# Two fused transformer blocks with product-key expert lookup and gated feed-forward

A Trainium2 kernel in Tile, and a series of changes to it. Each change is traced through the code, then its result is given.

The kernel runs two transformer blocks over 256 tokens of width 1024, with the activations kept in large SBUF tiles that pass from use to use by tag, one slot per tag. Weight blocks stream in through `Weights`: DMAs fill a ring of seven raw buffers, most blocks are split into a high and a low part, and `mm3` combines the parts in three TensorE matmuls that accumulate in PSUM. ScalarE and VectorE evacuate PSUM, while generators driven by `Steps` interleave attention, query and top-k work with the main loops. The expert phase has 33 passes of eight steps; GpSimd gathers u and v rows by index, VectorE forms the dot products, and TensorE adds the weighted v rows one pass later. Tracked reads and writes order the engines, and a tile's slot passes on once its last reader is done.

## The inputs

The reference program's inputs, by name, type and shape:

~~~text
x: float32 [1, 256, 1024]
c: float32 [1, 1024]
w_ada: float32 [1, 1024, 6144]
b_ada: float32 [1, 6144]
norm_mix_g: float32 [1, 1024]
w_in: float32 [1, 1024, 4096]
pool_w: float32 [1, 4, 128, 128]
pool_scale: float32 [1, 512]
w_branch_pool: float32 [1, 512, 1024]
w_branch_attn: float32 [1, 512, 1024]
w_out: float32 [1, 1024, 1024]
norm_ffn_g: float32 [1, 1024]
peer_wq: float32 [1, 1024, 2048]
peer_sub_keys: float32 [1, 8, 2, 128, 128]
peer_u: float32 [1, 16384, 1024]
peer_v: float32 [1, 16384, 1024]
norm_final_g: float32 [1024]
w_in_2: float32 [1, 1024, 3080]
b_forget_2: float32 [1, 8]
rel_bias_2: float32 [1, 8, 257]
w_out_2: float32 [1, 1024, 1024]
ln1_g_2: float32 [1, 1024]
ln1_b_2: float32 [1, 1024]
w_up_2: float32 [1, 1024, 5632]
conv_w_2: float32 [1, 3, 5632]
conv_b_2: float32 [1, 5632]
w_down_2: float32 [1, 2816, 1024]
ln2_g_2: float32 [1, 1024]
ln2_b_2: float32 [1, 1024]
~~~

## The kernel

This version passes the check below. Parts that the changes do not touch are left out, as marked.

~~~python
from contextlib import ExitStack
import concourse.bass as bass
import concourse.tile as tile
from concourse import mybir
from concourse._compat import with_exitstack
F32 = mybir.dt.float32
F32R = mybir.dt.float32r
I32 = mybir.dt.int32
U32 = mybir.dt.uint32
AF = mybir.ActivationFunctionType
OP = mybir.AluOpType
AX = mybir.AxisListType
T, D = 256, 1024
KC = D // 128
NKEY = 128
NH, K = 8, 16
BIG = 1e30
EPS = 1e-6
LN_EPS = 1e-5
ALPHA = 2.0 ** 0.25
D_FF = 2816
FC = D_FF // 128
class Weights:
    def __init__(self, nc, pool, blocks, raw_ahead, split_ahead):
        self.nc, self.pool, self.blocks = nc, pool, blocks
        self.raw_ahead, self.split_ahead = raw_ahead, split_ahead
        self.raw, self.parts, self.ring, self.n_raw, self.n_split = {}, {}, set(), 0, 0
        self.limit, self.queue = len(blocks), nc.sync
    def _tile(self, i, tag, dt, bufs):
        a, b = self.blocks[i][1]
        t = self.pool.tile([128, 1056], dt, tag=tag, name=tag, bufs=bufs)
        return t[:, :a * b].rearrange("p (a b) -> p a b", a=a)
# ... lines 33 to 43 left out
    def place(self, i, t):
        a, b = self.blocks[i][1]
        self.raw[i] = t[:, :a * b].rearrange("p (a b) -> p a b", a=a)
        self.queue.dma_start(self.raw[i], self.blocks[i][0])
    def prefetch(self, upto=None):
        upto = min(len(self.blocks) if upto is None else upto, self.limit)
        while self.n_raw < upto and (self.n_raw in self.raw or len(self.ring) < self.raw_ahead):
            i = self.n_raw
            if i not in self.raw:
                self.raw[i] = self._tile(i, "raw", F32, self.raw_ahead)
                self.queue.dma_start(self.raw[i], self.blocks[i][0])
                self.ring.add(i)
            self.n_raw += 1
    def ensure(self, first, upto):
        self.ring = {i for i in self.ring if i >= first}
        self.prefetch()
        while self.n_split < min(upto, self.n_raw):
            self._split(self.n_split)
            self.n_split += 1
            self.prefetch()
    def get(self, i, ahead=None):
        self.ensure(i, i + (ahead or self.split_ahead))
        return self.parts.pop(i)
class Steps:
    def __init__(self, *gens):
        self.gens = list(gens)
    def run(self, n=1):
        for _ in range(n):
            while self.gens:
                try:
                    next(self.gens[0])
                    break
                except StopIteration:
                    self.gens.pop(0)
    def drain(self):
        while self.gens:
            self.run()
@with_exitstack
def fused_blocks_kernel(ctx: ExitStack, tc: tile.TileContext, a, out: bass.AP):
    nc = tc.nc
    ctx.enter_context(tc.manual_schedule())
    const = ctx.enter_context(tc.tile_pool(name="const", bufs=1))
    big = ctx.enter_context(tc.tile_pool(name="big", bufs=1))
    wpool = ctx.enter_context(tc.tile_pool(name="wpool", bufs=1))
    ps = ctx.enter_context(tc.tile_pool(name="ps", bufs=1, space=bass.MemoryType.PSUM))
    def slot(tag, name, dt=F32):
        return big.tile([128, 2048], dt, tag=tag, name=name)
    def slot3(tag, name, a_, dt=F32):
        return slot(tag, name, dt).rearrange("p (a b) -> p a b", a=a_)
    def mm_tile(name="mm"):
        return ps.tile([128, 512], F32, tag="mm", name=name, bufs=2)
    def aux_tile(name="aux"):
        return ps.tile([128, 512], F32, tag="aux", name=name, bufs=2)
    def mm3(o, lh, ll, rh, rl, first, last):
        nc.tensor.matmul(o, lh, rh, start=first, stop=False)
        nc.tensor.matmul(o, lh, rl, start=False, stop=False)
        nc.tensor.matmul(o, ll, rh, start=False, stop=last)
    def split(hi, lo, src):
        nc.scalar.copy(hi, src)
        nc.vector.tensor_tensor(lo, src, hi.bitcast(F32), op=OP.subtract)
    blocks, W = [], {}
    def block(src, shape, do_split=True):
        blocks.append((src, shape, do_split))
        return len(blocks) - 1
    def cols(key, w, c0, n):
        src = w[:, c0:c0 + n].rearrange("(k p) f -> p k f", p=128)
        W[key] = [block(src[:, k:k + 4], (4, n)) for k in range(0, w.shape[0] // 128, 4)]
    def add_dot(n):
        W["dot", n] = block(a["w_ada_t"][n * 128:(n + 1) * 128].rearrange("p (o f) -> p o f", o=1), (1, 1024), False)
    def add_ada(g, kc, half):
        c0 = g * 2048 + half * 1024
        W["ada", g, kc, half] = block(a["w_ada"][0][kc * 128:(kc + 1) * 128, c0:c0 + 1024]
                                      .rearrange("p (o f) -> p o f", o=2), (2, 512), False)
    def in_block(j, g):
        src = a["w_in"][0][g * 512:(g + 1) * 512, j * 256:(j + 1) * 256].rearrange("(k p) f -> p k f", p=128)
        W.setdefault(("in", j), []).append(block(src, (4, 256)))
    FIRST = (2, 3, 4, 5)
# ... lines 121 to 135 left out
    for j in range(4):
        cols(("out", j), a["w_out"][0], j * 256, 256)
    for j in range(8):
        cols(("wq", j), a["peer_wq"][0], j * 256, 256)
    in2_order = [1544, 2056, 2568, 1800, 2312, 2824, 256, 768, 1280, 0, 512, 1024]
    for c0 in in2_order:
        cols(("in2", c0), a["w_in_2"][0], c0, 264 if c0 == 1280 else 256)
    w_out2 = a["w_out_2"][0].rearrange("(k p) f -> p k f", p=128)
    for g in (1, 0):
        for j in range(4):
            W["out2", g, j] = block(w_out2[:, 4 * g:4 * g + 4, j * 256:(j + 1) * 256], (4, 256))
    w_up, w_down = a["w_up_2"][0], a["w_down_2"][0]
    for j in range(FC // 2 + 1):
        if j < FC // 2:
            cols(("up", j, 0), w_up, j * 256, 256)
            cols(("up", j, 1), w_up, D_FF + j * 256, 256)
        if j > 0:
            for kc in (2 * j - 2, 2 * j - 1):
                W["down", kc] = block(w_down[kc * 128:(kc + 1) * 128].rearrange("p (o f) -> p o f", o=1), (1, 1024))
    ws = Weights(nc, wpool, blocks, 7, 4)
    side, ada_side = [Steps()], [Steps()]
    def ends(outs, i, kc, n):
        return kc == 0 and i == 0, kc == n - 1 and i == len(outs) - 1
    def token_major(key, acts, outs, steps=(1, 1), shared=True):
        n = len(W[key]) * 4
        for g, i in enumerate(W[key]):
            w = ws.get(i)
            for t, o in enumerate(outs):
                ts = slice(t * 128, (t + 1) * 128)
                for k in range(4):
                    kc = 4 * g + k
                    h, l = acts(kc)
                    mm3(o, h[:, ts], l[:, ts], w[0][:, k, :], w[1][:, k, :], *(ends(outs, t, kc, n) if shared else (kc == 0, kc == n - 1)))
            ada_side[0].run()
            side[0].run(steps[g])
    def feature_major(key, acts, outs, steps=(1, 1)):
        n = len(W[key]) * 4
        for g, i in enumerate(W[key]):
            w = ws.get(i)
            for f, o in enumerate(outs):
                fs = slice(f * 128, (f + 1) * 128)
                for k in range(4):
                    kc = 4 * g + k
                    h, l = acts(kc)
                    mm3(o, w[0][:, k, fs], w[1][:, k, fs], h, l, *ends(outs, f, kc, n))
            ada_side[0].run()
            side[0].run(steps[g])
    def parts(hi, lo):
        return lambda kc: (hi[:, kc, :], lo[:, kc, :])
    def halves(o):
        return [o[:, 0:256], o[:, 256:512]]
    def pair3(o):
        return o.rearrange("p (c t) -> p c t", c=2)
    c_col = const.tile([128, 2, KC], F32, name="c_col")
# ... lines 190 to 195 left out
    vcol = const.tile([128, 76], F32, name="vcol")
    nc.sync.dma_start(vcol, a["cols1"])
    ws.prefetch(6)
    ident = const.tile([128, 128], F32, name="ident")
    nc.scalar.dma_start(ident, a["ident"])
    es = ExitStack()
    tmp = es.enter_context(tc.tile_pool(name="tmp1", bufs=2))
    pp = es.enter_context(tc.tile_pool(name="pp1", bufs=1, space=bass.MemoryType.PSUM))
    ones = const.tile([128, 128], F32, name="ones")
    nc.vector.memset(ones, 1.0)
    eps_t = const.tile([128, 2], F32, name="eps_t")
# ... lines 207 to 211 left out
    G_MIX, P_SCALE, G_FFN, G_FIN = 48, 56, 60, 68
    modc = const.tile([128, 48], F32, name="modc")
    def square_sums(o, sq, dcs):
        for dc in dcs:
            for t in range(2):
                nc.tensor.matmul(o[:, t:t + 1], sq[:, dc, t * 128:(t + 1) * 128], ones[:, 0:1],
                                 start=dc == 0 and t == 0, stop=dc == KC - 1 and t == 1)
    def rstd_rows(o, rstd):
        nc.scalar.activation(rstd, o[:, 0:2], AF.Sqrt, bias=eps_t[:, 0:1], scale=1.0 / D)
        nc.vector.reciprocal(rstd, rstd)
        rows = o[:, 128:384]
        for t in range(2):
            nc.tensor.matmul(rows[:, t * 128:(t + 1) * 128], rstd[:, t:t + 1].to_broadcast([128, 128]), ident,
                             start=t == 0, stop=t == 1)
        return rows
    def softmax(tmp, neg):
        mn = tmp.tile([128, 2], F32, tag="mn", name="mn")
        sm = tmp.tile([128, 2], F32, tag="sm", name="sm")
        p = tmp.tile([128, 384], F32, tag="p", name="p", bufs=3)
# ... lines 231 to 240 left out
    def attention(pp, tmp, qT, kT, v, logits, y_hi, y_lo, heads=range(8)):
        p, pts, yp = {}, {}, {}
        for i in range(8 + 3):
            if 0 <= i - 2 < 8:
                h = heads[i - 2]
                pt = pp.tile([128, 384], F32, tag="s", name="pt", bufs=2)
                for n in range(3):
                    nc.tensor.transpose(pt[:, n * 128:(n + 1) * 128], p[h][:, n * 128:(n + 1) * 128], ident)
                pts[h] = tmp.tile([128, 384], F32, tag="pts", name="pts")
                nc.scalar.copy(pts[h], pt)
            if 0 <= i - 3 < 8:
                h = heads[i - 3]
                c, b = h // 2, 64 * (h % 2)
                if b == 0:
                    yp[c] = pp.tile([128, 256], F32, tag="y", name="yp", bufs=1)
# ... lines 256 to 262 left out
            if i < 8:
                h = heads[i]
                c, b = h // 2, 64 * (h % 2)
                sc = pp.tile([128, 384], F32, tag="s", name="sc", bufs=2)
# ... lines 267 to 272 left out
                neg = tmp.tile([128, 384], F32, tag="neg", name="neg")
# ... lines 274 to 277 left out
    rstd = const.tile([128, 2], F32, name="rstd")
    nc.scalar.activation(sq, xT, AF.Square)
    xn = slot3("F", "xn", KC)
    def mod_dot(n):
        w = ws.get(W["dot", n], 1)
        nc.vector.scalar_tensor_tensor(ada_out, w[:, 0], 1.0, c_all, op0=OP.mult, op1=OP.mult, accum_out=modc[:, n:n + 1])
    mod_row = {}
    def modulation():
        for g in (1, 2):
            mp = pp.tile([128, 512], F32, tag="o", name="mp")
            for kc in range(KC):
                for half in range(2):
# ... lines 290 to 294 left out
                    if (kc, half) == (KC - 1, 1):
                        mod_row[g] = tmp.tile([128, 512], F32, tag="modrow", name="modrow", bufs=1)
# ... lines 297 to 300 left out
    def mod_columns(g):
        mt = aux_tile("mt")
        for b in range(4):
            nc.tensor.transpose(mt[:, b * 128:(b + 1) * 128], mod_row[g][:, b * 128:(b + 1) * 128], ident)
        v = mt.rearrange("p (b j r) -> p j b r", b=4, j=4)[:, :, :, 0]
        s = slice(16 * g, 16 * g + 16)
        nc.vector.tensor_tensor(modc[:, s].rearrange("p (j b) -> p j b", j=4), v,
                                vcol[:, s].rearrange("p (j b) -> p j b", j=4), op=OP.add)
    A1 = const.tile([128, KC], F32, name="A1")
    def subtract(lo, full, hi):
        nc.vector.tensor_tensor(lo, full, hi.bitcast(F32), op=OP.subtract)
    def affine_split(his, los, fulls, srcs, scales, biases, between=None):
        last = None
        for hi, lo, f, src, scale, bias in zip(his, los, fulls, srcs, scales, biases):
            nc.scalar.activation(hi, src, AF.Identity, bias=bias, scale=scale)
            nc.vector.tensor_scalar(f, src, scale, bias, op0=OP.mult, op1=OP.add)
            if last:
                subtract(*last)
            last = (lo, f, hi)
            if between:
                next(between, None)
        subtract(*last)
    def blocks_of(t):
        return [t[:, kc, :] for kc in range(KC)]
    def columns(t, c0=0):
        return [t[:, c0 + kc:c0 + kc + 1] for kc in range(KC)]
    hh, hl = slot3("C", "hh", KC, F32R), slot3("D", "hl", KC, F32R)
    full = (tmp.tile([128, 256], F32, tag="mtmp", name="mtmp", bufs=3) for _ in range(KC))
# ... lines 329 to 333 left out
    qk_ps = [mm_tile(), mm_tile()] + [pp.tile([128, 512], F32, tag=tag, name="qk_ps") for tag in ("o", "y")]
    raws = {}
    def rope(j):
        rp = aux_tile("rp")
        nc.tensor.matmul(rp, rot, raws[j], start=True, stop=True)
        t = tmp.tile([128, 2, 256], F32, tag="rtmp", name="rtmp")
        nc.vector.tensor_tensor(t, pair3(rp), cs[:, 1:2, :].to_broadcast([128, 2, 256]), op=OP.mult)
        dst = qk[:, 2 * (j - 2):2 * (j - 2) + 2, :]
        nc.vector.tensor_tensor(dst, pair3(raws[j]), cs[:, 0:1, :].to_broadcast([128, 2, 256]), op=OP.mult)
        nc.vector.tensor_tensor(dst, dst, t, op=OP.add)
    for g in range(2):
        ks = slice(4 * g, 4 * g + 4)
        for kc in range(4 * g, 4 * g + 4):
            mod_dot(8 + kc)
            mod_dot(kc)
            if kc == 2:
                sq_ps = aux_tile()
                square_sums(sq_ps, sq, range(KC))
                rs = rstd_rows(sq_ps, rstd)
            if kc in (3, 4):
                nc.vector.tensor_tensor(xn[:, ks], xT[:, ks], rs[:, None, :].to_broadcast([128, 4, 256]), op=OP.mult)
        for c0 in (4 * g, 8 + 4 * g):
            nc.vector.tensor_tensor(modc[:, c0:c0 + 4], modc[:, c0:c0 + 4], vcol[:, c0:c0 + 4], op=OP.add)
        nc.vector.scalar_tensor_tensor(A1[:, ks], modc[:, 8 + 4 * g:12 + 4 * g], 1.0,
                                       vcol[:, G_MIX + 4 * g:G_MIX + 4 * g + 4], op0=OP.add, op1=OP.mult)
        affine_split(blocks_of(hh)[ks], blocks_of(hl)[ks], full, blocks_of(xn)[ks], columns(A1)[ks], columns(modc)[ks],
                     (ws.ensure(W["in", FIRST[0]][g], W["in", FIRST[0]][g] + n) for n in (0, 1, 1, 2)))
        if g == 0:
            rot = tmp.tile([128, 128], F32, name="rot", bufs=1)
            nc.scalar.dma_start(rot, a["rot"])
            cs = tmp.tile([128, 2, 256], F32, name="cs", bufs=1)
            nc.scalar.dma_start(cs, a["rope"])
        for j, o in zip(FIRST, qk_ps):
            w = ws.get(W["in", j][g])
            for f, of in enumerate(halves(o)):
                fs = slice(f * 128, (f + 1) * 128)
                for k in range(4):
                    kc = 4 * g + k
                    mm3(of, w[0][:, k, fs], w[1][:, k, fs], *h_parts(kc), *ends(halves(o), f, kc, KC))
            if g == 1:
                if j > FIRST[0]:
                    rope(j - 1)
                raws[j] = tmp.tile([128, 512], F32, tag="qraw", name="qraw")
                nc.scalar.activation(raws[j], o, AF.Copy, scale=-0.125 if j < 4 else 1.0)
    rope(FIRST[-1])
    cmask = const.tile([128, 384], F32, name="cmask")
    nc.sync.dma_start(cmask, a["cmask"])
    band = slot("K", "band")[:, :1536].rearrange("p (g f) -> p g f", g=4)
    nc.sync.dma_start(band, a["band"])
    pw = tmp.tile([128, 4, 128], F32, name="pw", bufs=1)
    nc.sync.dma_start(pw, a["pool_w"][0].rearrange("g i o -> i g o"))
    keyT = slot3("L", "keyT", 16)
    nc.sync.dma_start(keyT, a["keys_t"])
    nc.vector.tensor_tensor(c_col[:, 0], c_col[:, 0], c_col[:, 1], op=OP.mult)
    c_rep = const.tile([128, KC, 32], F32, name="c_rep")
    nc.vector.tensor_copy(c_rep, c_col[:, 0, :, None].to_broadcast([128, KC, 32]))
    ada_side[0] = Steps(modulation())
    def token_block(j, dst):
        o = mm_tile()
        token_major(("in", j), h_parts, halves(o))
        c0 = (j % 2) * 256
        nc.scalar.copy(dst[:, :, c0:c0 + 256], pair3(o))
    token_block(6, vtok)
    token_block(7, vtok)
    class CausalLogits:
        add = None
        @staticmethod
        def finish(h, neg, sc):
            nc.vector.tensor_tensor(neg, sc, cmask, op=OP.add)
    def two_parts(tag, name):
        t = slot3(tag, name, 8, F32R)
        return t[:, 0:4, :], t[:, 4:8, :]
    yh, yl = two_parts("I", "y_moba")
    poh, pol = two_parts("J", "y_pool")
    def pool_steps():
        df = {}
        for i in range(5):
            if i > 0:
# ... lines 412 to 414 left out
                m = tmp.tile([128, 256], F32, tag="pm", name="pm")
                nc.scalar.activation(m, o[:, :256], AF.Copy, scale=vcol[:, P_SCALE + g:P_SCALE + g + 1])
                split(poh[:, g, :], pol[:, g, :], m)
            if i < 4:
                gs = slice(i * 128, (i + 1) * 128)
                o = aux_tile("pl")
                nc.tensor.matmul(o[:, 0:256], utok[:, 0, gs], band[:, i, 0:256], start=True, stop=False)
                nc.tensor.matmul(o[:, 128:256], utok[:, 1, gs], band[:, i, 256:384], start=False, stop=True)
                df[i] = tmp.tile([128, 256], F32, tag="df", name="df")
                nc.scalar.copy(df[i], o[:, :256])
            yield
    side[0] = Steps(attention(pp, tmp, qT, kT, vtok, CausalLogits, yh, yl), pool_steps())
    token_block(0, utok)
    token_block(1, utok)
    gate = [slot3("E", "gate_p", KC), slot3("F", "gate_a", KC)]
    for j in range(8, 16):
        o = mm_tile()
        feature_major(("in", j), h_parts, halves(o))
        fc, b = (2 * (j - 8)) % 8, (j - 8) // 4
        if j == 11:
            nc.scalar.activation(gate[0][:, 0:6], gate[0][:, 0:6], AF.Sigmoid)
        nc.scalar.activation(gate[b][:, fc:fc + 2, :], pair3(o), AF.Copy if j < 11 else AF.Sigmoid)
    side[0].drain()
    warm = const.tile([128, 1], F32, name="warm")
    nc.scalar.activation(warm, eps_t[:, 0:1], AF.Sqrt)
    mh, ml = slot3("C", "mh", KC, F32R), slot3("D", "ml", KC, F32R)
    for j in range(4):
        m = []
        for n, (key, y) in enumerate((("bp", parts(poh, pol)), ("ba", parts(yh, yl)))):
            o = mm_tile()
            feature_major((key, j), y, halves(o))
            t = tmp.tile([128, 2, 256], F32, tag=f"m{n}", name=f"m{n}")
            nc.vector.tensor_tensor(t, pair3(o), gate[n][:, 2 * j:2 * j + 2], op=OP.mult)
            m.append(t)
        nc.vector.tensor_tensor(m[0], m[0], m[1], op=OP.add)
        split(mh[:, 2 * j:2 * j + 2, :], ml[:, 2 * j:2 * j + 2, :], m[0])
    mod_columns(2)
    A2 = const.tile([128, KC], F32, name="A2")
    nc.vector.scalar_tensor_tensor(A2, modc[:, 32:40], 1.0, vcol[:, G_FFN:G_FFN + 8], op0=OP.add, op1=OP.mult)
    sq2 = slot3("E", "sq2", KC)
    xa = slot3("A", "xa", KC)
    sq_ps = pp.tile([128, 512], F32, tag="y", name="sq_ps2")
    for j in range(4):
        o = mm_tile()
        feature_major(("out", j), parts(mh, ml), halves(o))
        if j:
            square_sums(sq_ps, sq2, (2 * j - 2, 2 * j - 1))
        for f in range(2):
            dc = 2 * j + f
            nc.vector.scalar_tensor_tensor(xT[:, dc, :], o[:, f * 256:(f + 1) * 256], modc[:, 16 + dc:17 + dc],
                                           xT[:, dc, :], op0=OP.mult, op1=OP.add)
            nc.scalar.activation(sq2[:, dc, :], xT[:, dc, :], AF.Square)
            nc.scalar.activation(xa[:, dc, :], xT[:, dc, :], AF.Copy, scale=A2[:, dc:dc + 1])
    square_sums(sq_ps, sq2, (6, 7))
    rs = rstd_rows(sq_ps, rstd)
    h2h, h2l = slot3("C", "h2h", KC, F32R), slot3("D", "h2l", KC, F32R)
    h2T = slot3("F", "h2T", KC)
    rs_sb = tmp.tile([128, 256], F32, name="rs_sb", bufs=1)
    nc.scalar.copy(rs_sb, rs)
    shift2 = columns(modc, 24)
    def h2_rest(kc):
        nc.vector.scalar_tensor_tensor(h2l[:, kc, :], xa[:, kc, :], shift2[kc], h2h[:, kc, :].bitcast(F32),
                                       op0=OP.add, op1=OP.subtract)
    for kc in (2, 4, 6):
        nc.gpsimd.tensor_tensor(xa[:, kc, :], xa[:, kc, :], rs_sb, op=OP.mult)
    for kc in range(KC):
        if kc not in (2, 4, 6):
            nc.vector.tensor_tensor(xa[:, kc, :], xa[:, kc, :], rs, op=OP.mult)
        nc.scalar.activation(h2h[:, kc, :], xa[:, kc, :], AF.Identity, bias=shift2[kc])
        if kc:
            h2_rest(kc - 1)
    h2_rest(KC - 1)
    for kc in range(KC):
        nc.scalar.activation(h2T[:, kc, :], xa[:, kc, :], AF.Identity, bias=shift2[kc])
    es.close()
    es = ExitStack()
    pp = es.enter_context(tc.tile_pool(name="pp2", bufs=1, space=bass.MemoryType.PSUM))
    kp = es.enter_context(tc.tile_pool(name="kp", bufs=2))
    iota16 = const.tile([128, 16], F32, name="iota16")
    nc.gpsimd.iota(iota16, pattern=[[1, 16]], base=0, channel_multiplier=0, allow_small_or_imprecise_dtypes=True)
    scores, experts, gsm = {}, {}, {}
    def queries(h):
        o = mm_tile()
        for g, i in enumerate(W["wq", h]):
            w = ws.get(i)
            for f in range(2):
                fs = slice(f * 128, (f + 1) * 128)
                for k in range(4):
                    kc = 4 * g + k
                    mm3(o[:, f * 256:(f + 1) * 256], w[0][:, k, fs], w[1][:, k, fs], h2h[:, kc, :], h2l[:, kc, :],
                        kc == 0 and f == 0, kc == KC - 1 and f == 1)
            if g == 0:
                yield
        qv = kp.tile([128, 512], F32, tag="qv", name="qv")
        nc.scalar.copy(qv, o)
        yield
        sp = aux_tile("sp")
        for t in range(2):
            for f in range(2):
                nc.tensor.matmul(sp[:, (2 * t + f) * 128:(2 * t + f + 1) * 128],
                                 qv[:, f * 256 + t * 128:f * 256 + t * 128 + 128], keyT[:, 2 * h + f, :],
                                 start=True, stop=True)
        scores[h] = kp.tile([128, 4, 128], F32, tag="scores", name="scores", bufs=8)
        nc.scalar.copy(scores[h], sp.rearrange("p (a b) -> p a b", a=4))
        yield
    def top16(vals, idx, src, scratch):
        nc.vector.max(vals[:, 0:8], src)
        nc.vector.max_index(idx[:, 0:8], vals[:, 0:8], src)
        yield
        nc.vector.match_replace(scratch, vals[:, 0:8], src, -3e38)
        nc.vector.max(vals[:, 8:16], scratch)
        nc.vector.max_index(idx[:, 8:16], vals[:, 8:16], scratch)
        yield
    def topk(t, h):
        s = scores[h][:, 2 * t:2 * t + 2]
        sv = kp.tile([128, 2, K], F32, tag="sv", name="sv")
        si = kp.tile([128, 2, K], U32, tag="si", name="si")
        cv = kp.tile([128, K], F32, tag="cv", name="cv")
        ci = kp.tile([128, K], U32, tag="ci", name="ci")
        scr = kp.tile([128, 256], F32, tag="scr", name="scr", bufs=1)
        for i in range(2):
            yield from top16(sv[:, i], si[:, i], s[:, i], scr[:, :128])
        cand = kp.tile([128, K, K], F32, tag="cand", name="cand", bufs=1)
        nc.vector.tensor_tensor(cand, sv[:, 0, :, None].to_broadcast([128, K, K]),
                                sv[:, 1, None, :].to_broadcast([128, K, K]), op=OP.add)
        flat = cand.rearrange("p a b -> p (a b)")
        sif = kp.tile([128, 2, K], F32, tag="sif", name="sif")
        nc.vector.tensor_copy(sif, si)
        rc = kp.tile([128, 2, K], U32, tag="rc", name="rc")
        rcf = kp.tile([128, 2, K], F32, tag="rcf", name="rcf")
        sel = kp.tile([128, 2, K], F32, tag="sel", name="sel")
        ex = kp.tile([128, K], I32, tag="ex", name="ex", bufs=3)
        experts[t, h] = ex
        def select(k0, n):
            ks = slice(k0, k0 + n)
            nc.vector.tensor_single_scalar(rc[:, 0, ks], ci[:, ks], 4, op=OP.logical_shift_right)
            nc.vector.tensor_single_scalar(rc[:, 1, ks], ci[:, ks], 15, op=OP.bitwise_and)
            nc.vector.tensor_copy(rcf[:, :, ks], rc[:, :, ks])
            yield
            for f in range(2):
                eq = kp.tile([128, K, K], F32, tag="eq", name="eq", bufs=1)
                e = eq[:, 0:n]
                nc.vector.tensor_tensor(e, rcf[:, f, ks, None].to_broadcast([128, n, K]),
                                        iota16[:, None, :].to_broadcast([128, n, K]), op=OP.is_equal)
                nc.vector.tensor_tensor(e, e, sif[:, f, None, :].to_broadcast([128, n, K]), op=OP.mult)
                nc.vector.tensor_reduce(sel[:, f, ks], e, axis=AX.X, op=OP.add)
                yield
            nc.vector.scalar_tensor_tensor(ex[:, ks], sel[:, 0, ks], float(NKEY), sel[:, 1, ks], op0=OP.mult, op1=OP.add)
        best = top16(cv, ci, flat, scr)
        if (t, h) == (0, 0):
            next(best)
            yield from select(0, 8)
            yield
            yield from best
            yield from select(8, 8)
        else:
            yield from best
            yield from select(0, 16)
        ng = kp.tile([128, 1], F32, tag="ng", name="ng")
        nc.vector.tensor_single_scalar(ng, cv[:, 0:1], -1.0, op=OP.mult)
        g = kp.tile([128, K], F32, tag="g", name="g", bufs=3)
        sm = kp.tile([128, 1], F32, tag="gs", name="gs")
        nc.scalar.activation(g, cv, AF.Exp, bias=ng, accum_out=sm)
        nc.vector.reciprocal(sm, sm)
        nc.vector.tensor_scalar(g, g, sm, None, op0=OP.mult)
        gsm[t, h] = g
        yield
    def token_rows(o, src, t, c0, n):
        for i in range(n):
            nc.tensor.transpose(o[:, i * 128:(i + 1) * 128], src[:, c0 + i, t * 128:(t + 1) * 128], ident)
    tags = {"u": ["E", "H", "I"], "v": ["J", "G", "A"]}
    tables = {"u": a["peer_u"][0], "v": a["peer_v"][0]}
    counts, rows = {"u": 0, "v": 0}, {}
    def gather(kind, unit, k):
        if k % 2 == 0:
            rows[kind] = slot3(tags[kind][counts[kind] % 3], kind + "rows", 2)
            counts[kind] += 1
        g = rows[kind][:, k % 2, :]
        nc.gpsimd.indirect_dma_start(out=g, out_offset=None, in_=tables[kind],
                                     in_offset=bass.IndirectOffsetOnAxis(ap=experts[unit][:, k:k + 1], axis=0))
        return g
    gates = slot3("K", "gates", 2)
    gate2, gfin = gates[:, 0], gates[:, 1]
    st = const.tile([128, 4], F32, name="st")
    def finish_tile(t, acc):
        y = slot3("F", "y_peer", 2)
        for n in range(2):
            s = slice(n * 512, (n + 1) * 512)
            x1 = aux_tile()
            token_rows(x1, xT, t, 4 * n, 4)
            nc.vector.tensor_tensor(y[:, 0, s], acc[:, s], gate2[:, s], op=OP.mult)
            nc.vector.tensor_tensor(y[:, 1, s], y[:, 0, s], x1, op=OP.add)
            nc.scalar.activation(y[:, 0, s], y[:, 1, s], AF.Square, accum_out=st[:, n:n + 1])
        nc.vector.tensor_tensor(st[:, 2:3], st[:, 0:1], st[:, 1:2], op=OP.add)
        nc.scalar.activation(st[:, 3:4], st[:, 2:3], AF.Sqrt, bias=eps_t[:, 0:1], scale=1.0 / D)
        nc.vector.reciprocal(st[:, 3:4], st[:, 3:4])
        for n in range(2):
            s = slice(n * 512, (n + 1) * 512)
            nc.vector.scalar_tensor_tensor(xin[:, t, s], y[:, 1, s], st[:, 3:4], gfin[:, s], op0=OP.mult, op1=OP.mult)
            o = aux_tile()
            for i in range(4):
                nc.tensor.transpose(o[:, i * 128:(i + 1) * 128], xin[:, t, (4 * n + i) * 128:(4 * n + i + 1) * 128], ident)
            o4 = o.rearrange("p (a b) -> p a b", a=4)
            hi, lo = (p[:, 4 * n:4 * n + 4, t * 128:(t + 1) * 128] for p in (xh, xl))
            split(hi, lo, o4)
    Steps(queries(0)).drain()
    h2rows = pp.tile([128, 1024], F32, tag="h2", name="h2rows")
    token_rows(h2rows, h2T, 0, 0, KC)
    next_topk = Steps(topk(0, 0), topk(0, 1))
    next_topk.run(8)
    dot = kp.tile([128, 1024], F32, tag="dot", name="dot", bufs=1)
    more_queries = Steps(queries(1))
    units = [(t, h) for t in range(2) for h in range(NH)]
    HK = K // 2
    runs = [(unit, half) for unit in units for half in range(2)]
    wgts = {}
    act = None
    for n, run in enumerate(runs + [None]):
        prev = runs[n - 1] if n else None
        if run:
            unit, half = run
            after = units[n // 2 + 1] if n // 2 + 1 < len(units) else None
            if half == 0:
                act = kp.tile([128, K], F32, tag="act", name="act")
                if after and n:
                    next_topk = Steps(topk(*after))
                if n // 2 + 2 < NH:
                    more_queries.gens.append(queries(n // 2 + 2))
            if run == ((1, 0), 0):
                h2rows = pp.tile([128, 1024], F32, tag="h2", name="h2rows")
                token_rows(h2rows, h2T, 1, 0, KC)
        if n == 12:
            xin = slot3("L", "xin", 2)
            nc.sync.dma_start(gfin, a["norm_final_g"][None, :].to_broadcast([128, D]))
            for c in range(0, KC, 4):
                o = aux_tile()
                for i in range(4):
                    nc.tensor.transpose(o[:, i * 128:(i + 1) * 128],
                                        modc[:, 40 + c + i:41 + c + i].to_broadcast([128, 128]), ident)
                nc.scalar.copy(gate2[:, c * 128:(c + 4) * 128], o)
        if prev and prev[0][1] == 0 and prev[1] == 0:
            acc = pp.tile([128, 1024], F32, tag="acc", name="acc")
        for k in range(HK):
            if run:
                u = gather("u", unit, half * HK + k)
            if prev:
                v = gather("v", prev[0], prev[1] * HK + k)
            if run:
                nc.vector.scalar_tensor_tensor(dot, u, 1.0, h2rows, op0=OP.mult, op1=OP.mult,
                                               accum_out=act[:, half * HK + k:half * HK + k + 1])
            if n == 0 and k < 3:
                more_queries.run()
            elif k in (3, 6):
                more_queries.run()
            next_topk.run(2 if n == 1 else 1)
            if prev:
                dg = kp.tile([128, 128], F32, tag="dg", name="dg", bufs=3)
                nc.scalar.activation(dg, ident, AF.Copy, scale=wgts[prev][:, k:k + 1])
                for c in range(2):
                    s = slice(c * 512, (c + 1) * 512)
                    nc.tensor.matmul(acc[:, s], dg, v[:, s], start=prev == ((prev[0][0], 0), 0) and k == 0,
                                     stop=prev == ((prev[0][0], NH - 1), 1) and k == HK - 1)
        if run:
            if half == 1:
                next_topk.drain()
            w = kp.tile([128, HK], F32, tag="wgt", name="wgt")
            ks = slice(half * HK, (half + 1) * HK)
            nc.scalar.activation(w, act[:, ks], AF.Gelu)
            nc.vector.tensor_tensor(w, w, gsm[unit][:, ks], op=OP.mult)
            wgts[run] = w
        if n == len(runs) - 1:
            nc.scalar.activation(warm, eps_t[:, 0:1], AF.Sqrt)
        if prev and prev[0][1] == NH - 1 and prev[1] == 1:
            if prev[0][0] == 0:
                xh, xl = slot3("C", "xh", KC, F32R), slot3("D", "xl", KC, F32R)
            finish_tile(prev[0][0], acc)
    es.close()
    es = ExitStack()
    pp = es.enter_context(tc.tile_pool(name="pp3", bufs=1, space=bass.MemoryType.PSUM))
    fp = es.enter_context(tc.tile_pool(name="fp", bufs=2))
    def to_features(src, hi, lo, scale, bias):
        tiles = [mm_tile(), aux_tile(), mm_tile(), aux_tile()]
        for kc in range(KC):
            for t in range(2):
                nc.tensor.transpose(tiles[kc // 2][:, (kc % 2) * 256 + t * 128:(kc % 2) * 256 + (t + 1) * 128],
                                    src[:, t, kc * 128:(kc + 1) * 128], ident)
        full = (fp.tile([128, 256], F32, tag="feat", name="feat", bufs=3) for _ in range(KC))
        affine_split(blocks_of(hi), blocks_of(lo), full, [o for t in tiles for o in halves(t)], columns(scale),
                     columns(bias))
# ... lines 704 to 706 left out
    tri = fp.tile([128, 128], F32, name="tri", bufs=1)
    nc.sync.dma_start(tri, a["tri"])
    bfg = fp.tile([128, 8], F32, name="bfg", bufs=1)
    nc.sync.dma_start(bfg, a["b_forget_2"].to_broadcast([128, 8]))
    col2 = const.tile([128, 192], F32, name="col2")
# ... lines 712 to 720 left out
    ftok = fp.tile([128, 2, 8], F32, name="ftok", bufs=1)
    lf = fp.tile([128, 2, 8], F32, name="lf", bufs=1)
    ncum = fp.tile([128, 2, 8], F32, name="ncum", bufs=1)
    x_parts = parts(xh, xl)
    def features2(c0, dst, scale, steps=(0, 0)):
        o = mm_tile()
        feature_major(("in2", c0), x_parts, halves(o), steps)
        nc.scalar.activation(dst, pair3(o), AF.Copy, scale=scale)
    def tokens2(c0, dst, steps=(0, 0)):
        o = mm_tile()
        token_major(("in2", c0), x_parts, halves(o), steps)
        nc.scalar.copy(dst, pair3(o))
# ... lines 733 to 744 left out
        def finish(h, neg, sc):
            for i, s in enumerate((slice(0, 128), slice(128, 384))):
                nc.vector.scalar_tensor_tensor(neg[:, s], sc[:, s], ncum[:, i, h:h + 1], cmask[:, s],
                                               op0=OP.add, op1=OP.add)
# ... lines 749 to 751 left out
        def finish(h, neg, sc):
            nc.vector.tensor_tensor(neg, sc, biases[h // 4][:, h % 4], op=OP.subtract)
            nc.vector.memset(neg[0:64, 64:128], BIG)
            nc.vector.memset(neg[0:64, 320:384], BIG)
# ... lines 756 to 769 left out
    sp_ = fp.tile([128, 2, 8], F32, name="sp_", bufs=1)
# ... lines 771 to 777 left out
    def cum_steps():
        o = aux_tile()
        nc.tensor.matmul(o[:, 0:8], tri, lf[:, 0], start=True, stop=True)
        nc.tensor.matmul(o[:, 8:16], ones, lf[:, 0], start=True, stop=False)
        nc.tensor.matmul(o[:, 8:16], tri, lf[:, 1], start=False, stop=True)
        nc.scalar.activation(ncum, o[:, 0:16].rearrange("p (t h) -> p t h", t=2), AF.Copy, scale=-1.0)
        yield
# ... lines 785 to 790 left out
    def out2(g, j, y, order=(0, 1, 2, 3)):
        w = ws.get(W["out2", g, j])
        for t in range(2):
            ts = slice(t * 128, (t + 1) * 128)
            for k in order:
                h, l = y(k)
                mm3(mixed[j][:, t * 256:(t + 1) * 256], h[:, ts], l[:, ts], w[0][:, k, :], w[1][:, k, :],
                    g == 1 and k == order[0] and t == 0, g == 0 and k == order[-1] and t == 1)
# ... lines 799 to 806 left out
    def row_stats(fp, bs):
        mv = fp.tile([128, 4], F32, tag="mv", name="mv")
        nc.vector.bn_aggr(mv[:, 0:2], bs.rearrange("p a b -> p (a b)"))
        nc.scalar.activation(mv[:, 2:3], mv[:, 1:2], AF.Sqrt, bias=eps_t[:, 1:2])
        nc.vector.reciprocal(mv[:, 2:3], mv[:, 2:3])
        nc.vector.scalar_tensor_tensor(mv[:, 3:4], mv[:, 0:1], -1.0, mv[:, 2:3], op0=OP.mult, op1=OP.mult)
        return mv
    def gain_bias(x, gb):
        nc.vector.tensor_tensor(x, x, gb[:, 0], op=OP.mult)
        nc.vector.tensor_tensor(x, x, gb[:, 1], op=OP.add)
    r1 = slot3("E", "r1", 2)
    bs = fp.tile([128, 2, 4, 6], F32, name="bs", bufs=1)
# ... lines 819 to 836 left out
    pp = es.enter_context(tc.tile_pool(name="pp4", bufs=1, space=bass.MemoryType.PSUM))
    fp = es.enter_context(tc.tile_pool(name="fp4", bufs=2))
    down = [pp.tile([128, 1024], F32, tag=f"down{t}", name=f"down{t}") for t in range(2)]
    def conv(o, c, tag):
        u = fp.tile([128, 2, 256], F32, tag=tag, name=tag)
# ... lines 842 to 851 left out
    def down_proj(kc, w, tiles=(0, 1)):
        yh_, yl_ = y[kc // 2]
        for t in tiles:
            ts = slice((kc % 2) * 256 + t * 128, (kc % 2) * 256 + (t + 1) * 128)
            for n in range(2):
                ns = slice(n * 512, (n + 1) * 512)
                mm3(down[t][:, ns], yh_[:, ts], yl_[:, ts], w[0][:, 0, ns], w[1][:, 0, ns], kc == 0, kc == FC - 1)
    for j in range(FC // 2 + 1):
# ... lines 860 to 874 left out
        if j < FC // 2:
            nc.scalar.activation(us[1], us[1], AF.Gelu_apprx_tanh)
            nc.vector.tensor_tensor(us[0], us[0], us[1], op=OP.mult)
            y[j] = [fp.tile([128, 512], F32R, tag=n, name=n) for n in ("yh", "yl")]
            split(*y[j], us[0].rearrange("p a b -> p (a b)"))
    o_ap = out[0].rearrange("(t p) d -> p t d", p=128)
    r2 = slot3("E", "r2", 2)
    bs = fp.tile([128, 2, 2, 6], F32, name="bs", bufs=1)
    nc.scalar.activation(warm, eps_t[:, 0:1], AF.Sqrt)
    for t in range(2):
        for n in range(2):
            s = slice(n * 512, (n + 1) * 512)
            nc.vector.scalar_tensor_tensor(r2[:, t, s], xm[:, t, s], ALPHA, down[t][:, s], op0=OP.mult, op1=OP.add)
            nc.vector.bn_stats(bs[:, t, n], r2[:, t, s])
        mv = row_stats(fp, bs[:, t])
        for n in range(2):
            s = slice(n * 512, (n + 1) * 512)
            nc.vector.scalar_tensor_tensor(r2[:, t, s], r2[:, t, s], mv[:, 0:1], lnp[1][:, 0, s],
                                           op0=OP.subtract, op1=OP.mult)
            nc.vector.scalar_tensor_tensor(r2[:, t, s], r2[:, t, s], mv[:, 2:3], lnp[1][:, 1, s],
                                           op0=OP.mult, op1=OP.add)
            nc.sync.dma_start(o_ap[:, t, s], r2[:, t, s])
    es.close()
_NAMES = ["c", "w_ada", "w_in", "pool_w", "w_branch_pool", "w_branch_attn", "w_out", "peer_wq", "peer_u", "peer_v", "norm_final_g", "w_in_2", "b_forget_2", "w_out_2", "ln1_g_2", "ln1_b_2", "w_up_2",
          "w_down_2", "ln2_g_2", "ln2_b_2"]
def _constants(np):
    c = {"ident": np.eye(128, dtype=np.float32)}
    rot = np.zeros((128, 128), np.float32)
    for b in (0, 64):
        for i in range(8):
            rot[b + 8 + i, b + i] = -1.0
            rot[b + i, b + 8 + i] = 1.0
    c["rot"] = rot
    half = 8
    inv = np.float32(500000.0) ** (-np.arange(half, dtype=np.float32) / np.float32(half))
    ang = np.arange(T, dtype=np.float32)[:, None] * inv[None, :].astype(np.float32)
    rope = np.zeros((128, 2, T), np.float32)
    rope[:, 0] = 1.0
    for b in (0, 64):
        for i in range(16):
            rope[b + i, 0] = np.cos(ang[:, i % 8])
            rope[b + i, 1] = np.sin(ang[:, i % 8])
    c["rope"] = rope
    q, k = np.arange(128)[:, None], np.arange(128)[None, :]
    m = np.where(k <= q, 0.0, BIG).astype(np.float32)
    c["cmask"] = np.concatenate([m, np.zeros((128, 128), np.float32), m], axis=1)
    c["tri"] = (q <= k).astype(np.float32)
    band = np.zeros((128, 4, 384), np.float32)
    for g, w in enumerate((2, 4, 8, 16)):
        full = np.zeros((T, T), np.float32)
        for t in range(T):
            lo = max(t + 1 - w, 0)
            full[lo:t + 1, t] = np.float32(1.0) / np.float32(min(t + 1, w))
            full[t, t] -= np.float32(1.0)
        band[:, g, 0:256] = full[0:128]
        band[:, g, 256:384] = full[128:256, 128:256]
    c["band"] = band
    return c
def kernel(**inputs):
# ... lines 934 to 954 left out
    aps = {n: nc.dram_tensor(f"in_{n}_dram", v.shape, _mybir.dt.from_np(v.dtype), kind="ExternalInput").ap()
           for n, v in arrays.items()}
    o = nc.dram_tensor("out_0_dram", (1, T, D), _mybir.dt.from_np(np.dtype("float32")), kind="ExternalOutput").ap()
# ... lines 958 to 962 left out
~~~

## The check

Each version is built for the chip and then run in the instruction-level simulator with its race detector on. The run must end, and the outputs must be finite and agree with the reference within bounds. A version can fail by a data race (a PSUM bank conflict among them), a semaphore race, a deadlock, NaN or inf, wrong values, a read of memory that it has not written, or a refusal by the build. The simulator fills memory that was never written with NaN and refuses most reads of bytes that still belong to an earlier tile. Tile gives a tile its slot at its first write; tiles of one tag take their slots in the order in which the code first writes them, while other ready work may be reordered; a deadlock over slots is found when the kernel is built.

## Change 1, to the kernel above

~~~diff
--- before.py
+++ after.py
@@ -90,8 +90,11 @@
         return big.tile([128, 2048], dt, tag=tag, name=name)
     def slot3(tag, name, a_, dt=F32):
         return slot(tag, name, dt).rearrange("p (a b) -> p a b", a=a_)
-    def mm_tile(name="mm"):
-        return ps.tile([128, 512], F32, tag="mm", name=name, bufs=2)
+    mm_all = ps.tile([128, 1024], F32, name="mm_all")
+    mm_count = [0]
+    def mm_tile():
+        mm_count[0] += 1
+        return mm_all[:, 512 * (mm_count[0] % 2):512 * (mm_count[0] % 2) + 512]
     def aux_tile(name="aux"):
         return ps.tile([128, 512], F32, tag="aux", name=name, bufs=2)
     def mm3(o, lh, ll, rh, rl, first, last):
~~~

The change replaces the two rotating buffers of tag mm by one PSUM tile, mm_all, whose two halves mm_tile() hands out in turn. Two things are to be checked: whether each half of mm_all is one whole PSUM bank, so that a start flag clears no bits of the other half, and whether every reader of a half is ordered before the matmuls of the second-next mm_tile() call.

`mm_all` is [128, 1024] fp32, which is 4096 bytes per partition, and PSUM tiles are padded to whole banks, so it fills two banks of 2 KiB, as many as the two buffers of tag mm did. `mm_tile()` returns columns 0 to 511 or 512 to 1023, 2048 bytes each. The Trainium skill's page "PSUM — Partial Sum Buffer" says that a first matmul clears written-bits only in the bank holding its output. A `start=True` in one half therefore leaves the sums in the other half alone.

`qk_ps` takes both halves, and the `raws[j]` activations read both before `token_block(6)` calls again. The token, gate, merge and out loops each read their `o` before the next call. `queries(h)` yields in mid-sum, but `Steps` stays on one generator until it ends, so `nc.scalar.copy(qv, o)` precedes the next `mm_tile()`. In `to_features` two halves are live and `affine_split` reads both. `features2` and `tokens2` read their `o` before they return. Each reader in the printed lines is thus written before the matmuls that reuse its half, and the tracked write-after-read on that bank makes those matmuls wait.

Verdict: it passes the check.

Result: the version passed the check.

## Change 2, on top of change 1

~~~diff
--- before.py
+++ after.py
@@ -156,6 +156,11 @@
             for kc in (2 * j - 2, 2 * j - 1):
                 W["down", kc] = block(w_down[kc * 128:(kc + 1) * 128].rearrange("p (o f) -> p o f", o=1), (1, 1024))
     ws = Weights(nc, wpool, blocks, 7, 4)
+    wq_blocks = [i for j in range(8) for i in W["wq", j]]
+    def place(tag, first):
+        t = slot3(tag, "wq" + tag, 2)
+        for n in range(2):
+            ws.place(wq_blocks[first + n], t[:, n])
     side, ada_side = [Steps()], [Steps()]
     def ends(outs, i, kc, n):
         return kc == 0 and i == 0, kc == n - 1 and i == len(outs) - 1
@@ -440,6 +445,8 @@
     side[0].drain()
     warm = const.tile([128, 1], F32, name="warm")
     nc.scalar.activation(warm, eps_t[:, 0:1], AF.Sqrt)
+    place("G", 2)
+    place("K", 11)
     mh, ml = slot3("C", "mh", KC, F32R), slot3("D", "ml", KC, F32R)
     for j in range(4):
         m = []
@@ -454,6 +461,7 @@
     mod_columns(2)
     A2 = const.tile([128, KC], F32, name="A2")
     nc.vector.scalar_tensor_tensor(A2, modc[:, 32:40], 1.0, vcol[:, G_FFN:G_FFN + 8], op0=OP.add, op1=OP.mult)
+    place("J", 4)
     sq2 = slot3("E", "sq2", KC)
     xa = slot3("A", "xa", KC)
     sq_ps = pp.tile([128, 512], F32, tag="y", name="sq_ps2")
@@ -487,8 +495,6 @@
         if kc:
             h2_rest(kc - 1)
     h2_rest(KC - 1)
-    for kc in range(KC):
-        nc.scalar.activation(h2T[:, kc, :], xa[:, kc, :], AF.Identity, bias=shift2[kc])
     es.close()
     es = ExitStack()
     pp = es.enter_context(tc.tile_pool(name="pp2", bufs=1, space=bass.MemoryType.PSUM))
@@ -499,7 +505,7 @@
     def queries(h):
         o = mm_tile()
         for g, i in enumerate(W["wq", h]):
-            w = ws.get(i)
+            w = ws.get(i, 2 if h == 0 else None)
             for f in range(2):
                 fs = slice(f * 128, (f + 1) * 128)
                 for k in range(4):
@@ -614,19 +620,24 @@
         for n in range(2):
             s = slice(n * 512, (n + 1) * 512)
             nc.vector.scalar_tensor_tensor(xin[:, t, s], y[:, 1, s], st[:, 3:4], gfin[:, s], op0=OP.mult, op1=OP.mult)
+        for n in range(2):
             o = aux_tile()
             for i in range(4):
                 nc.tensor.transpose(o[:, i * 128:(i + 1) * 128], xin[:, t, (4 * n + i) * 128:(4 * n + i + 1) * 128], ident)
             o4 = o.rearrange("p (a b) -> p a b", a=4)
             hi, lo = (p[:, 4 * n:4 * n + 4, t * 128:(t + 1) * 128] for p in (xh, xl))
             split(hi, lo, o4)
+    first_in2 = W["in2", in2_order[0]][0]
+    ws.limit = first_in2 + 2
     Steps(queries(0)).drain()
+    for kc in range(KC):
+        nc.scalar.activation(h2T[:, kc, :], xa[:, kc, :], AF.Identity, bias=shift2[kc])
     h2rows = pp.tile([128, 1024], F32, tag="h2", name="h2rows")
     token_rows(h2rows, h2T, 0, 0, KC)
     next_topk = Steps(topk(0, 0), topk(0, 1))
     next_topk.run(8)
     dot = kp.tile([128, 1024], F32, tag="dot", name="dot", bufs=1)
-    more_queries = Steps(queries(1))
+    more_queries = Steps(*(queries(h) for h in range(1, NH)))
     units = [(t, h) for t in range(2) for h in range(NH)]
     HK = K // 2
     runs = [(unit, half) for unit in units for half in range(2)]
@@ -641,20 +652,21 @@
                 act = kp.tile([128, K], F32, tag="act", name="act")
                 if after and n:
                     next_topk = Steps(topk(*after))
-                if n // 2 + 2 < NH:
-                    more_queries.gens.append(queries(n // 2 + 2))
+            if n == 14:
+                token_rows(mm_all, h2T, 1, 0, KC)
             if run == ((1, 0), 0):
-                h2rows = pp.tile([128, 1024], F32, tag="h2", name="h2rows")
-                token_rows(h2rows, h2T, 1, 0, KC)
+                h2rows = mm_all
         if n == 12:
             xin = slot3("L", "xin", 2)
-            nc.sync.dma_start(gfin, a["norm_final_g"][None, :].to_broadcast([128, D]))
-            for c in range(0, KC, 4):
-                o = aux_tile()
-                for i in range(4):
-                    nc.tensor.transpose(o[:, i * 128:(i + 1) * 128],
-                                        modc[:, 40 + c + i:41 + c + i].to_broadcast([128, 128]), ident)
-                nc.scalar.copy(gate2[:, c * 128:(c + 4) * 128], o)
+            gates = slot3("K", "gates", 2)
+            gate2, gfin = gates[:, 0], gates[:, 1]
+            for dst, src in ((gate2, modc[:, 40:48]), (gfin, vcol[:, G_FIN:G_FIN + 8])):
+                for c in range(0, KC, 4):
+                    o = aux_tile()
+                    for i in range(4):
+                        nc.tensor.transpose(o[:, i * 128:(i + 1) * 128],
+                                            src[:, c + i:c + i + 1].to_broadcast([128, 128]), ident)
+                    nc.scalar.copy(dst[:, c * 128:(c + 4) * 128], o)
         if prev and prev[0][1] == 0 and prev[1] == 0:
             acc = pp.tile([128, 1024], F32, tag="acc", name="acc")
         for k in range(HK):
@@ -665,9 +677,7 @@
             if run:
                 nc.vector.scalar_tensor_tensor(dot, u, 1.0, h2rows, op0=OP.mult, op1=OP.mult,
                                                accum_out=act[:, half * HK + k:half * HK + k + 1])
-            if n == 0 and k < 3:
-                more_queries.run()
-            elif k in (3, 6):
+            if n == 0 and k in (0, 1, 2, 4, 6) or 0 < n < 4 and k % 2 or n >= 4 and k in (3, 6):
                 more_queries.run()
             next_topk.run(2 if n == 1 else 1)
             if prev:
@@ -677,6 +687,10 @@
                     s = slice(c * 512, (c + 1) * 512)
                     nc.tensor.matmul(acc[:, s], dg, v[:, s], start=prev == ((prev[0][0], 0), 0) and k == 0,
                                      stop=prev == ((prev[0][0], NH - 1), 1) and k == HK - 1)
+        if not run:
+            ws.limit, ws.queue = len(blocks), nc.gpsimd
+            ws.prefetch()
+            ws.queue = nc.sync
         if run:
             if half == 1:
                 next_topk.drain()
@@ -898,7 +912,7 @@
                                            op0=OP.mult, op1=OP.add)
             nc.sync.dma_start(o_ap[:, t, s], r2[:, t, s])
     es.close()
-_NAMES = ["c", "w_ada", "w_in", "pool_w", "w_branch_pool", "w_branch_attn", "w_out", "peer_wq", "peer_u", "peer_v", "norm_final_g", "w_in_2", "b_forget_2", "w_out_2", "ln1_g_2", "ln1_b_2", "w_up_2",
+_NAMES = ["c", "w_ada", "w_in", "pool_w", "w_branch_pool", "w_branch_attn", "w_out", "peer_wq", "peer_u", "peer_v", "w_in_2", "b_forget_2", "w_out_2", "ln1_g_2", "ln1_b_2", "w_up_2",
           "w_down_2", "ln2_g_2", "ln2_b_2"]
 def _constants(np):
     c = {"ident": np.eye(128, dtype=np.float32)}
~~~

The change preloads six wq blocks into G, K and J, caps prefetch, moves h2T and gates later, runs queries earlier and keeps the second h2rows in mm_all. Two things are to be checked: whether every placed block is split before code that a v gather or gates write on its tag holds up, and whether queries is done with mm_all before token_rows writes it at n == 14.

`ensure(i, i + 4)` splits as far as block i + 3. The last "out" `get` therefore splits `wq_blocks` 0 to 2. `queries(h)` gets blocks 2h and 2h + 1 in three runs of `more_queries`. Run 1, at n == 0, k == 0, gets block 2 and splits 3, 4 and 5, which completes G (2, 3) and J (4, 5). The v gathers start at n == 1: J at k == 0, G at k == 2. K holds 11 and 12, split when blocks 8 and 9 are fetched, in runs 10 and 11 at n == 2. K's next writer is the `gates` made at n == 12; the earlier `gates` object is never written and takes no slot. Every split precedes the write that takes its tag.

Seven heads need 21 runs: five at n == 0, twelve over n == 1 to 3, two each at n == 4 and 5. The last `nc.scalar.copy(qv, o)` is run 20, at n == 5. `token_rows(mm_all, h2T, 1, 0, KC)` is written at n == 14, after that read, and `h2rows` names `mm_all` only from n == 16.

Verdict: it passes the check.

Result: the version passed the check.

## Change 3, on top of change 2

~~~diff
--- before.py
+++ after.py
@@ -445,7 +445,7 @@
     side[0].drain()
     warm = const.tile([128, 1], F32, name="warm")
     nc.scalar.activation(warm, eps_t[:, 0:1], AF.Sqrt)
-    place("G", 2)
+    place("G", 7)
     place("K", 11)
     mh, ml = slot3("C", "mh", KC, F32R), slot3("D", "ml", KC, F32R)
     for j in range(4):
@@ -461,7 +461,7 @@
     mod_columns(2)
     A2 = const.tile([128, KC], F32, name="A2")
     nc.vector.scalar_tensor_tensor(A2, modc[:, 32:40], 1.0, vcol[:, G_FFN:G_FFN + 8], op0=OP.add, op1=OP.mult)
-    place("J", 4)
+    place("J", 9)
     sq2 = slot3("E", "sq2", KC)
     xa = slot3("A", "xa", KC)
     sq_ps = pp.tile([128, 512], F32, tag="y", name="sq_ps2")
@@ -591,7 +591,7 @@
     def token_rows(o, src, t, c0, n):
         for i in range(n):
             nc.tensor.transpose(o[:, i * 128:(i + 1) * 128], src[:, c0 + i, t * 128:(t + 1) * 128], ident)
-    tags = {"u": ["E", "H", "I"], "v": ["J", "G", "A"]}
+    tags = {"u": ["E", "H", "I"], "v": ["A", "J", "G"]}
     tables = {"u": a["peer_u"][0], "v": a["peer_v"][0]}
     counts, rows = {"u": 0, "v": 0}, {}
     def gather(kind, unit, k):
@@ -602,8 +602,6 @@
         nc.gpsimd.indirect_dma_start(out=g, out_offset=None, in_=tables[kind],
                                      in_offset=bass.IndirectOffsetOnAxis(ap=experts[unit][:, k:k + 1], axis=0))
         return g
-    gates = slot3("K", "gates", 2)
-    gate2, gfin = gates[:, 0], gates[:, 1]
     st = const.tile([128, 4], F32, name="st")
     def finish_tile(t, acc):
         y = slot3("F", "y_peer", 2)
~~~

The change places later wq blocks in G and J, reorders the v tags to A, J, G, and drops the early gates tile. Two things are to be checked: whether the splits of the blocks placed in J and G can run without waiting on work queued behind the first v gather into each tag, and whether gate2 and gfin are bound and written before finish_tile reads them.

`ensure(i, i + 4)` splits as far as block i + 3, so `wq_blocks[m]` is split when block m - 3 is fetched. `queries(h)` fetches 2h and 2h + 1 in three runs, and n == 0 makes five runs. G's blocks 7 and 8 are split in runs 4 and 5; its first v gather is at n == 1, k == 4. J's blocks 9 and 10 are split in runs 7 and 8, at n == 1, k == 3 and k == 5, but J's first v gather is at k == 2.

J's one slot is held by wqJ. GpSimd, in the written order under `tc.manual_schedule()`, stops at that gather, and the u gather of k == 3 stays behind it. VectorE, in the written order under `tc.manual_schedule()`, stops at the `dot` instruction reading that u. The split of 9 follows; its low part, raw minus high, needs VectorE or GpSimd. Neither moves, so wqJ keeps the slot.

`gate2` and `gfin` are bound and copied at n == 12 and first read by `finish_tile` at n == 16; that place holds.

Verdict: it deadlocks.

Result: the version deadlocked.

~~~text
DeadlockException: Deadlock detected!
Tile vrows_2643 (needed by I-2646, InstDMACopy from kernel.py::602) is waiting for a slot of tag 'J' of pool 'big' (bufs=1); all of that tag's slots are held by wqJ_1935.
If the tiles on a line above must be live at the same time, raise bufs= for their tag or give some of them another tag.
  line 973, in kernel: with _tile.TileContext(nc) as tc:
~~~

## Change 4, on top of change 2

~~~diff
--- before.py
+++ after.py
@@ -591,7 +591,7 @@
     def token_rows(o, src, t, c0, n):
         for i in range(n):
             nc.tensor.transpose(o[:, i * 128:(i + 1) * 128], src[:, c0 + i, t * 128:(t + 1) * 128], ident)
-    tags = {"u": ["E", "H", "I"], "v": ["J", "G", "A"]}
+    tags = {"u": ["E", "H", "I"], "v": ["A", "G", "J"]}
     tables = {"u": a["peer_u"][0], "v": a["peer_v"][0]}
     counts, rows = {"u": 0, "v": 0}, {}
     def gather(kind, unit, k):
@@ -602,8 +602,6 @@
         nc.gpsimd.indirect_dma_start(out=g, out_offset=None, in_=tables[kind],
                                      in_offset=bass.IndirectOffsetOnAxis(ap=experts[unit][:, k:k + 1], axis=0))
         return g
-    gates = slot3("K", "gates", 2)
-    gate2, gfin = gates[:, 0], gates[:, 1]
     st = const.tile([128, 4], F32, name="st")
     def finish_tile(t, acc):
         y = slot3("F", "y_peer", 2)
~~~

The change reorders the v tags to A, G, J and drops the early gates tile, leaving the placed wq blocks as they were. Two things are to be checked: whether the last reads of xa in A come before the first v gather and do not depend on it, and whether the blocks placed in G and J are split before the v gathers that take those tags.

The tile `xa` in A is last read by the eight `nc.scalar.activation(h2T[:, kc, :], xa[:, kc, :], ...)` instructions after `Steps(queries(0)).drain()`. They need `xa`, `shift2` and the F slot, whose `gate_a` was last read in the merge loop. All of this is written before the expert loop. The first v gather, into A, comes at n == 1, k == 0, because n == 0 has no `prev`. The reads of `xa` depend on nothing that the gather produces, so A comes free.

G holds `wq_blocks` 2 and 3, and J holds 4 and 5. The last "out" `get` runs `ensure(i, i + 4)` and splits blocks 0 to 2. The first run of `more_queries`, at n == 0, k == 0, gets block 2 and splits 3, 4 and 5. The gathers into G and J begin at n == 1, k == 2 and k == 4, so each waits only on work written before it.

In K, blocks 11 and 12 are split at n == 2, and `gates` is made and written at n == 12, four passes before `finish_tile` reads it.

Verdict: it passes the check.

Result: the version passed the check.

## Change 5, on top of change 2

~~~diff
--- before.py
+++ after.py
@@ -445,8 +445,6 @@
     side[0].drain()
     warm = const.tile([128, 1], F32, name="warm")
     nc.scalar.activation(warm, eps_t[:, 0:1], AF.Sqrt)
-    place("G", 2)
-    place("K", 11)
     mh, ml = slot3("C", "mh", KC, F32R), slot3("D", "ml", KC, F32R)
     for j in range(4):
         m = []
@@ -461,7 +459,6 @@
     mod_columns(2)
     A2 = const.tile([128, KC], F32, name="A2")
     nc.vector.scalar_tensor_tensor(A2, modc[:, 32:40], 1.0, vcol[:, G_FFN:G_FFN + 8], op0=OP.add, op1=OP.mult)
-    place("J", 4)
     sq2 = slot3("E", "sq2", KC)
     xa = slot3("A", "xa", KC)
     sq_ps = pp.tile([128, 512], F32, tag="y", name="sq_ps2")
@@ -495,6 +492,8 @@
         if kc:
             h2_rest(kc - 1)
     h2_rest(KC - 1)
+    for kc in range(KC):
+        nc.scalar.activation(h2T[:, kc, :], xa[:, kc, :], AF.Identity, bias=shift2[kc])
     es.close()
     es = ExitStack()
     pp = es.enter_context(tc.tile_pool(name="pp2", bufs=1, space=bass.MemoryType.PSUM))
@@ -591,7 +590,7 @@
     def token_rows(o, src, t, c0, n):
         for i in range(n):
             nc.tensor.transpose(o[:, i * 128:(i + 1) * 128], src[:, c0 + i, t * 128:(t + 1) * 128], ident)
-    tags = {"u": ["E", "H", "I"], "v": ["J", "G", "A"]}
+    tags = {"u": ["E", "H", "I"], "v": ["A", "G", "J"]}
     tables = {"u": a["peer_u"][0], "v": a["peer_v"][0]}
     counts, rows = {"u": 0, "v": 0}, {}
     def gather(kind, unit, k):
@@ -602,8 +601,6 @@
         nc.gpsimd.indirect_dma_start(out=g, out_offset=None, in_=tables[kind],
                                      in_offset=bass.IndirectOffsetOnAxis(ap=experts[unit][:, k:k + 1], axis=0))
         return g
-    gates = slot3("K", "gates", 2)
-    gate2, gfin = gates[:, 0], gates[:, 1]
     st = const.tile([128, 4], F32, name="st")
     def finish_tile(t, acc):
         y = slot3("F", "y_peer", 2)
~~~

The change removes the place calls, computes h2T before es.close() as well as after queries(0), reorders the v tags to A, G, J and drops the early gates tile. Two things are to be checked: whether the raw ring alone can deliver every wq block under ws.limit without a circular wait, and whether both h2T passes read xa before a v gather takes A.

With nothing placed, `get(i)` cuts the ring to blocks from i on and `prefetch` fills it to seven, while the splits reach i + 3; raw data is always requested ahead of its split. The wq blocks are 0 to 15, and `ws.limit` stands at `first_in2 + 2`, block 18, so the cap falls only on in2 blocks. The raw DMA of block i + 6 reuses the buffer of block i - 1, whose split was written before it. That split in turn needs its own DMA, seven earlier on the sync queue. Each wait points backwards. No raw block lies in A, G or J, so no v gather needs a split to free its slot.

The first h2T pass stands before `es.close()` and the second after `Steps(queries(0)).drain()`. Both read the same `xa` and `shift2` and write the same values to the same tile, which `token_rows` reads afterwards. The first v gather, into A, is written at n == 1, k == 0, after both passes, and neither needs anything from it.

Verdict: it passes the check.

Result: the version passed the check.

## Change 6, on top of change 2

~~~diff
--- before.py
+++ after.py
@@ -445,7 +445,7 @@
     side[0].drain()
     warm = const.tile([128, 1], F32, name="warm")
     nc.scalar.activation(warm, eps_t[:, 0:1], AF.Sqrt)
-    place("G", 2)
+    place("G", 7)
     place("K", 11)
     mh, ml = slot3("C", "mh", KC, F32R), slot3("D", "ml", KC, F32R)
     for j in range(4):
@@ -461,7 +461,7 @@
     mod_columns(2)
     A2 = const.tile([128, KC], F32, name="A2")
     nc.vector.scalar_tensor_tensor(A2, modc[:, 32:40], 1.0, vcol[:, G_FFN:G_FFN + 8], op0=OP.add, op1=OP.mult)
-    place("J", 4)
+    place("J", 9)
     sq2 = slot3("E", "sq2", KC)
     xa = slot3("A", "xa", KC)
     sq_ps = pp.tile([128, 512], F32, tag="y", name="sq_ps2")
@@ -591,7 +591,7 @@
     def token_rows(o, src, t, c0, n):
         for i in range(n):
             nc.tensor.transpose(o[:, i * 128:(i + 1) * 128], src[:, c0 + i, t * 128:(t + 1) * 128], ident)
-    tags = {"u": ["E", "H", "I"], "v": ["J", "G", "A"]}
+    tags = {"u": ["E", "H", "I"], "v": ["A", "G", "J"]}
     tables = {"u": a["peer_u"][0], "v": a["peer_v"][0]}
     counts, rows = {"u": 0, "v": 0}, {}
     def gather(kind, unit, k):
@@ -602,8 +602,6 @@
         nc.gpsimd.indirect_dma_start(out=g, out_offset=None, in_=tables[kind],
                                      in_offset=bass.IndirectOffsetOnAxis(ap=experts[unit][:, k:k + 1], axis=0))
         return g
-    gates = slot3("K", "gates", 2)
-    gate2, gfin = gates[:, 0], gates[:, 1]
     st = const.tile([128, 4], F32, name="st")
     def finish_tile(t, acc):
         y = slot3("F", "y_peer", 2)
~~~

The change places wq blocks 7 and 8 in G and 9 and 10 in J, reorders the v tags to A, G, J, and drops the early gates tile. Two things are to be checked: whether blocks 7 and 8 are split before the first v gather into G, and whether the splits of blocks 9 and 10 depend on nothing queued behind the first v gather into J.

`ensure(i, i + 4)` splits as far as block i + 3, so `wq_blocks[m]` is split when block m - 3 is fetched. `queries(h)` fetches 2h and 2h + 1 in three runs, starting with h = 1, and n == 0 makes five runs. G's blocks 7 and 8 are split in runs 4 and 5, at n == 0, k == 4 and k == 6. G's first v gather is at n == 1, k == 2, so G holds.

J's blocks 9 and 10 are split in runs 7 and 8, at n == 1, k == 3 and k == 5. J's first v gather is at k == 4: block 9 has been read, block 10 has not, and wqJ still holds the only slot. GpSimd waits there, with the u gather of k == 5 behind it. VectorE, in written order under `tc.manual_schedule()`, waits for that u at the `dot` instruction ahead of run 8. Block 10's low part subtracts two tensors, and the Trainium skill's page "ScalarE: Activation LUTs" gives ACTIVATE only immediate or [128,1] scale and bias. That leaves VectorE or GpSimd, both stopped, so the circle is closed.

Verdict: it deadlocks.

Result: the version deadlocked.

~~~text
DeadlockException: Deadlock detected!
Tile vrows_2711 (needed by I-2714, InstDMACopy from kernel.py::602) is waiting for a slot of tag 'J' of pool 'big' (bufs=1); all of that tag's slots are held by wqJ_1935.
If the tiles on a line above must be live at the same time, raise bufs= for their tag or give some of them another tag.
  line 973, in kernel: with _tile.TileContext(nc) as tc:
~~~
